# A change to a kernel

A Trainium2 kernel in raw Bass. Each change is traced through the code before it is run; then its result is given, and at the end why.

## The inputs

From the reference program:

~~~python
D_MODEL = 1024
BATCH = 1
SEQ = 1024
DEPTH = 1
DEC_BATCH = 1
DEC_SEQ = 32
PAST_LEN = 1024
CHUNK = 64
HEAD_DIM = 64
H_A = 8
H_B = 8
KV_B = 2
G_B = H_B // KV_B
H_IDX = 8
D_IDX = 64
TOPK_MAX = 256
LEFT_CHUNKS = 8
A_WIN = LEFT_CHUNKS * CHUNK
REL_CLIP = 128
N_BUCKETS = 32
T5_MAX_DIST = 128
D_FF = -(-8 * D_MODEL // (3 * 256)) * 256
Q_BLOCK = 128
EPS = 1e-6
NEG = -1e30
WA = H_A * HEAD_DIM
WB = H_B * HEAD_DIM
WKVB = KV_B * HEAD_DIM
SPLITS = [WA, WA, WA, WB, WKVB, WKVB, H_IDX * D_IDX, D_IDX, H_IDX]
D_IN = sum(SPLITS)
IDX_SCALE = (H_IDX ** -0.5) * (D_IDX ** -0.5)
kernel_name = 'hybrid_chunkband_dsa_stream_step'
_drawn_inputs = setup_inputs
def setup_inputs(seed: int = 0) -> dict:
    key = jax.random.key(seed)
    ks = jax.random.split(key, 24)
    def nrm(k, shape, s):
        return jax.random.normal(k, shape, jnp.float32) * s
    a_cache = min(A_WIN, PAST_LEN)
    return {
        'x_prompt': nrm(ks[0], (BATCH, SEQ, D_MODEL), 1.0),
        'x_sample': nrm(ks[1], (DEC_BATCH, DEC_SEQ, D_MODEL), 1.0),
        'cache_a_k': nrm(ks[2], (DEPTH, DEC_BATCH, a_cache, H_A, HEAD_DIM), 1.0),
        'cache_a_v': nrm(ks[3], (DEPTH, DEC_BATCH, a_cache, H_A, HEAD_DIM), 1.0),
        'cache_b_k': nrm(ks[4], (DEPTH, DEC_BATCH, PAST_LEN, KV_B, HEAD_DIM), 1.0),
        'cache_b_v': nrm(ks[5], (DEPTH, DEC_BATCH, PAST_LEN, KV_B, HEAD_DIM), 1.0),
        'cache_b_kidx': nrm(ks[6], (DEPTH, DEC_BATCH, PAST_LEN, D_IDX), 1.0),
        'c_prompt': nrm(ks[7], (BATCH, D_MODEL), 1.0),
        'c_sample': nrm(ks[8], (DEC_BATCH, D_MODEL), 1.0),
        'w_ada': nrm(ks[9], (DEPTH, D_MODEL, 6 * D_MODEL), 0.3 * D_MODEL ** -0.5),
        'b_ada': nrm(ks[10], (DEPTH, 6 * D_MODEL), 0.01),
        'g_mix_pre': 1.0 + nrm(ks[11], (DEPTH, D_MODEL), 0.01),
        'g_mix_post': 1.0 + nrm(ks[12], (DEPTH, D_MODEL), 0.01),
        'w_in': nrm(ks[13], (DEPTH, D_MODEL, D_IN), D_MODEL ** -0.5),
        'w_out': nrm(ks[14], (DEPTH, WA + WB, D_MODEL), (WA + WB) ** -0.5),
        'rel_bias_a': nrm(ks[15], (DEPTH, H_A, 2 * REL_CLIP + 1), 0.5),
        't5_bias': nrm(ks[16], (N_BUCKETS, H_B), 0.5),
        'g_ffn_pre': 1.0 + nrm(ks[17], (DEPTH, D_MODEL), 0.01),
        'g_ffn_post': 1.0 + nrm(ks[18], (DEPTH, D_MODEL), 0.01),
        'w_gate': nrm(ks[19], (DEPTH, D_MODEL, D_FF), D_MODEL ** -0.5),
        'w_up': nrm(ks[20], (DEPTH, D_MODEL, D_FF), D_MODEL ** -0.5),
        'w_down': nrm(ks[21], (DEPTH, D_FF, D_MODEL), D_FF ** -0.5),
    }
def setup_inputs(seed=0):
    import zlib
    import numpy as np
    out = dict(_drawn_inputs(seed))
    spreads = {}
    factors = {'g_mix_pre': 3.063, 'g_mix_post': 8.0, 'g_ffn_pre': 8.0, 'g_ffn_post': 8.0}
    for name, (base, spread) in spreads.items():
        noise = np.random.default_rng([zlib.crc32(name.encode()), seed]).standard_normal(out[name].shape)
        drawn = base * np.exp(spread * noise) if base else spread * noise
        out[name] = __import__('jax').numpy.asarray(drawn.astype(out[name].dtype))
    for name, factor in factors.items():
        out[name] = (out[name] * factor).astype(out[name].dtype)
    return out
~~~

## The kernel

This version passes the check below. Parts that the changes do not touch are left out, as marked.

~~~python
import math
from contextlib import ExitStack
import numpy as np
import concourse.bass as bass
from concourse import mybir
F32 = mybir.dt.float32
I32 = mybir.dt.int32
ALU = mybir.AluOpType
ACT = mybir.ActivationFunctionType
AX = mybir.AxisListType
P = 128
D = 1024
KT = D // P
SEQ, DEC, PAST = 1024, 32, 1024
NT = SEQ // P + 1
SAMPLE = NT - 1
NTOK = SEQ + DEC
CHUNK, HD, HEADS = 64, 64, 8
# ... lines 19 to 22 left out
DFF = 2816
FT = DFF // P
DIN = 2888
EPS = 1e-6
BIG = 1e30
IDX_SCALE = (8 ** -0.5) * (64 ** -0.5)
NAT_W = 840
STRIP_A, STRIP_B = 768, 384
# ... lines 31 to 37 stand in the diff
R_LO, R_HI, R_MID, R_CNT, R_P, R_NP = 376, 384, 392, 400, 408, 416
R_NM, R_SUM, R_RINV = 424, 440, 456
R_SSM, R_RM, R_SSY, R_RY, R_SSF, R_RF = 472, 484, 496, 508, 520, 532
R_HALF, R_NSURE, R_NEED, R_TMP = 544, 545, 546, 548
R_M01 = 560
QA, QB, QI = 1024, 5248, 9472
KA, KB, KI = 13696, 17920, 20032
# ... lines 45 to 47 left out
HT = 36840
X = 45288
def rows_of(t):
    return DEC if t == SAMPLE else P
def first_key(t):
    return max(0, P * t - WIN)
def width_a(t):
    return WIN + DEC if t == SAMPLE else P * (t + 1) - first_key(t)
def width_b(t):
    return PAST + DEC if t == SAMPLE else P * (t + 1)
def score_at(t):
    return X + sum(width_b(s) for s in range(2, t))
def pieces(lo, hi, step):
    out = []
    while lo < hi:
        e = min(hi, (lo // step + 1) * step)
        out.append((lo, e))
        lo = e
    return out
def ring_plan(width, lag_ot, lag_w):
    units = [(t, h) for t in range(NT) for h in range(HEADS)]
    last = len(units) + 24
    plan = []
    for s in range(last):
# ... lines 72 to 75 left out
            items += [("T", u, b, min(4, blocks - b)) for b in range(0, blocks, 4)]
        for t in range(NT):
            if s == 8 * t + 8 + lag_ot:
                items.append(("O", t))
            if lag_w and s in (8 * t + 8 + lag_w, 8 * t + 9 + lag_w):
                items.append(("W", t, s - (8 * t + 8 + lag_w)))
        plan.append(items)
# ... lines 83 to 89 stand in the diff
        d_strip_b = nc.dram_tensor("scratch_strip_b", [HEADS, P, STRIP_B], F32, kind="Internal").ap()
        d_y = nc.dram_tensor("scratch_y", [NTOK, D], F32, kind="Internal").ap()
# ... lines 92 to 106 stand in the diff
        transposed(**S)
# ... lines 108 to 117 stand in the diff
    x_in = [sem(f"x_in{i}") for i in range(5)]
    ada_in = [sem(f"ada_in{i}") for i in range(3)]
    wnat_in = ctx.wnat_in = sem("wnat_in")
    silu_done, ada_mm, ada_row = sem("silu_done"), sem("ada_mm"), sem("ada_row")
    ss_zero, ss_done, var_done, rstd_done, xn_done = (sem(n) for n in (
        "ss_zero", "ss_done", "var_done", "rstd_done", "xn_done"))
    ident_done, strip_mm, strip_done, strip_out = (sem(n) for n in (
        "ident_done", "strip_mm", "strip_done", "strip_out"))
    ada_out, mod_in, mod_done = sem("ada_out"), sem("mod_in"), sem("mod_done")
    x_at = [KA + D * t for t in range(NT)]
    tab_a, strip_a, tab_b, hot_b, strip_b = (CA + 7168, HT + 6144, CA + 7456, CA + 7472, HT + 6912)
    junk = X + 6144
    def x_sem(t):
        return x_in[4 if t == SAMPLE else t // 2]
    with nc.Block() as block:
        @block.sync
        def _(sp):
            sp.dma_start(T3(R_C, 2, KT)[:, 0, :], ins["c_prompt"][0].rearrange("(p t) -> p t", t=KT)).then_inc(c_in, 16)
            sp.dma_start(T3(R_C, 2, KT)[:, 1, :], ins["c_sample"][0].rearrange("(p t) -> p t", t=KT)).then_inc(c_in, 16)
            xp = ins["x_prompt"][0].rearrange("(t p) d -> p t d", p=P)
            for c in range(12):
                if c >= 3:
                    sp.wait_ge(ada_mm, c - 2)
                sp.dma_start(T3(QA + 4096 * (c % 3), KT, 512), w_ada[:, :, 512 * c:512 * c + 512]).then_inc(ada_in[c % 3], 16)
                if c == 1:
                    sp.dma_start(T(HT, 6 * D, 2), ins["b_ada"][0].partition_broadcast(2)).then_inc(b_in, 16)
                if 2 <= c < 6:
                    i = c - 2
                    sp.dma_start(T3(x_at[2 * i], 2, D), xp[:, 2 * i:2 * i + 2, :]).then_inc(x_in[i], 16)
                if c == 6:
                    sp.dma_start(T(x_at[SAMPLE], D, DEC), ins["x_sample"][0]).then_inc(x_in[4], 16)
            w_in = ins["w_in"][0].rearrange("(t p) n -> p t n", p=P)
# ... lines 150 to 180 left out
        def _(act):
# ... lines 182 to 184 left out
            for t in range(NT):
# ... lines 186 to 189 left out
                nc.scalar.activation(T(junk, D, r), T(x_at[t], D, r), ACT.Square,
                                     accum_out=T(R_SS + t, 1, r)).then_inc(ss_done, 1)
        @block.tensor
        def _(pe):
# ... lines 194 to 197 left out
            for c in range(12):
# ... lines 199 to 202 left out
                for k in range(KT):
                    mm = nc.tensor.matmul(B(c % 2, 512, 2), T3(R_SC, KT, 2)[:, k, :], w[:, k, :],
# ... lines 205 to 207 left out
        def _(dve):
            nc.vector.memset(T(R_SS, NT), 1.0).then_inc(ss_zero, 1)
            dve.wait_ge(tab_in, 48)
            tab = T(tab_a, 2 * REL + 1, HEADS)
            nc.vector.tensor_scalar(T(strip_a, 511, HEADS), view(tab, [[0, 511]], 2 * REL), -1.0, None, ALU.mult).then_inc(strip_done, 1)
            nc.vector.tensor_scalar(T(strip_a + 511, 257, HEADS), view(tab, [[-1, 257]], 2 * REL), -1.0, None, ALU.mult).then_inc(strip_done, 1)
            dve.wait_ge(strip_mm, 1)
            nc.vector.tensor_scalar(T(strip_b, STRIP_B, HEADS), B(7, STRIP_B, HEADS), -1.0, None, ALU.mult).then_inc(strip_done, 1)
            dve.wait_ge(b_in, 16)
            def ada_rows(c):
                dve.wait_ge(ada_mm, c + 1)
                nc.vector.tensor_tensor(T(X + 512 * c, 512, 2), B(c % 2, 512, 2), T(HT + 512 * c, 512, 2), ALU.add).then_inc(ada_row, 1)
            for c in range(8):
                ada_rows(c)
            dve.wait_ge(ss_done, NT)
            nc.vector.tensor_scalar(T(R_RSTD, NT), T(R_SS, NT), 1.0 / D, EPS, ALU.mult, ALU.add).then_inc(var_done, 1)
            dve.wait_ge(rstd_done, 1)
            for t in range(NT):
                r = rows_of(t)
                nc.vector.tensor_scalar(T(x_at[t], D, r), T(x_at[t], D, r), T(R_RSTD + t, 1, r), None, ALU.mult).then_inc(xn_done, 1)
# ... lines 228 to 230 left out
            for i in range(2):
                for c in range(2):
                    nc.vector.scalar_tensor_tensor(T(R_SCALE + 16 * i + 8 * c, KT), T(R_MOD + 32 * i + 16 + 8 * c, KT), 1.0,
                                                   T(R_G + 8 * i, KT), ALU.add, ALU.mult).then_inc(mod_done, 1)
def turn_pe(nc, pe, turned, ht_act, ht_dve, x_at, T, B, ident):
    for j in range(17):
        if j >= 4:
            pe.wait_ge(ht_dve if j % 2 else ht_act, (j - 4) // 2 + 1)
# ... lines 239 to 248 stand in the diff
        scale = T(R_SCALE + 16 * mod + 8 * cond + ct, 1)
        shift = T(R_MOD + 32 * mod + 8 * cond + ct, 1)
        if odd:
            return nc.vector.tensor_scalar(out, src, scale, shift, ALU.mult, ALU.add)
        return nc.scalar.activation(out, src, ACT.Identity, bias=shift, scale=scale)
    for j in range(odd, 17, 2):
# ... lines 255 to 264 stand in the diff
    nat_mm, nat_act, nat_dve, wi_done = sem("nat_mm"), sem("nat_act"), sem("nat_dve"), sem("wi_done")
    doubled = sem("doubled")
    k_turned, k_act, k_dve, stored = sem("k_turned"), sem("k_act"), sem("k_dve"), sem("stored_nat")
    wb_in = ctx.wb_in = [sem(f"wb_in{i}") for i in range(4)]
# ... lines 269 to 274 stand in the diff
        def _(sp):
            for m in range(4):
# ... lines 277 to 283 stand in the diff
            wn = T3(CA, KT, NAT_W)
            for t in range(NT):
                r = rows_of(t)
                b0 = 0 if t % 2 else 6
                if t >= 2:
                    pe.wait_ge(nat_dve, t - 1)
                    pe.wait_ge(nat_act, t - 1)
                for bank, lo, n in ((b0, 0, 512), (b0 + 1, 512, NAT_W - 512)):
                    for k in range(KT):
                        mm = nc.tensor.matmul(B(bank, n, r), T(HT + NTOK * k + P * t, r), wn[:, k, lo:lo + n],
                                              start=(k == 0), stop=(k == KT - 1))
                mm.then_inc(nat_mm, 1)
            pe.wait_ge(doubled, 2 * NT)
            for j, (which, dst, t0, n) in enumerate(k_units):
                if j >= 4:
                    pe.wait_ge(k_dve if j % 2 else k_act, (j - 4) // 2 + 1)
                for i in range(n):
                    r = rows_of(t0 + i)
                    mm = nc.tensor.transpose(B(2 + j % 4, r, c0=P * i), T(twice + 384 * (t0 + i) + P * which, P, r), ident[0:r, 0:r])
                mm.then_inc(k_turned, 1)
        def k_read(eng, odd, done):
            for j in range(odd, len(k_units), 2):
                col, dst, t0, n = k_units[j]
                w = DEC if t0 == SAMPLE else P * n
                eng.wait_ge(k_turned, j + 1)
                copy = nc.vector.tensor_copy if odd else nc.scalar.copy
# ... lines 310 to 316 stand in the diff
                nc.scalar.copy(T(NAT + NAT_W * t + 512, NAT_W - 512, r), B(1 if t % 2 else 7, NAT_W - 512, r)).then_inc(nat_act, 1)
# ... lines 318 to 324 stand in the diff
                nc.vector.tensor_copy(T(NAT + NAT_W * t, 512, r), B(0 if t % 2 else 6, 512, r)).then_inc(nat_dve, 1)
                dve.wait_ge(nat_act, t + 1)
                to = T(twice + 384 * t, 1, r)
                nc.vector.tensor_copy(view(to, [[P, 2], [HD, 2], [1, HD]]),
                                      view(T(NAT + NAT_W * t + N_KB, 1, r), [[HD, 2], [0, 2], [1, HD]])).then_inc(doubled, 1)
                nc.vector.tensor_copy(view(to, [[HD, 2], [1, HD]], 256),
                                      view(T(NAT + NAT_W * t + N_KI, 1, r), [[0, 2], [1, HD]])).then_inc(doubled, 1)
            dve.wait_ge(nat_act, NT)
            nc.vector.tensor_scalar(T3(R_WI, NT, HEADS)[:, 0:SAMPLE, :], view(T(NAT + N_WI, 1), [[NAT_W, SAMPLE], [1, HEADS]]),
                                    IDX_SCALE, None, ALU.mult).then_inc(wi_done, 1)
            nc.vector.tensor_scalar(T(R_WI + HEADS * SAMPLE, HEADS, DEC), T(NAT + NAT_W * SAMPLE + N_WI, HEADS, DEC),
                                    IDX_SCALE, None, ALU.mult).then_inc(wi_done, 1)
            k_read(dve, 1, k_dve)
        @block.gpsimd
        def _(pool):
            pool.wait_ge(nat_dve, NT)
            pool.wait_ge(nat_act, NT)
            nat = T3(NAT, NT, NAT_W)
            small = nat[0:DEC, SAMPLE, :]
            def flat(ap, heads=True):
                return ap[0, 0].rearrange("s h d -> s (h d)") if heads else ap[0, 0]
            for dst, src in (
                (flat(outs["b_k_p"]).rearrange("(t p) c -> p t c", p=P), nat[:, 0:SAMPLE, N_KB:N_KB + 128]),
                (flat(outs["b_v_p"]).rearrange("(t p) c -> p t c", p=P), nat[:, 0:SAMPLE, N_VB:N_VB + 128]),
                (flat(outs["b_i_p"], False).rearrange("(t p) c -> p t c", p=P), nat[:, 0:SAMPLE, N_KI:N_KI + HD]),
                (flat(outs["a_v_p"]).rearrange("(t p) c -> p t c", p=P), nat[:, 4:SAMPLE, 0:512]),
                (flat(outs["b_k_s"]), small[:, N_KB:N_KB + 128]),
                (flat(outs["b_v_s"]), small[:, N_VB:N_VB + 128]),
# ... lines 353 to 360 left out
M_DST = [KA, QA, QB, QI]
WB = X
def load_wb(nc, sp, ins, m, T3):
    w_in = ins["w_in"][0].rearrange("(t p) n -> p t n", p=P)
    col = M_SRC[m // 4] + P * (m % 4)
    return sp.dma_start(T3(WB + D * (m % 4), KT, P), w_in[:, :, col:col + P])
def transposed(ctx, nc, ins, outs, sem, T, T3, B, view, ident, **_):
# ... lines 368 to 375 left out
    with nc.Block() as block:
# ... lines 377 to 392 left out
        def _(pe):
            for m in range(16):
# ... lines 395 to 399 left out
                for i, (lo, n) in enumerate(((0, 512), (512, 512), (SEQ, DEC))):
                    for k in range(KT):
                        mm = nc.tensor.matmul(B(3 * (m % 2) + i, n), w[:, k, :], T(HT + NTOK * k + lo, n),
                                              start=(k == 0), stop=(k == KT - 1))
                mm.then_inc(proj_mm, 1)
                if m < len(aux):
                    kind, a, half = aux[m]
                    if m >= 2:
                        pe.wait_ge(aux_read, m - 1)
                    bank = 6 + m % 2
                    if kind == "ka":
                        pe.wait_ge(ka_in, 16)
                        for i in range(4):
                            mm = nc.tensor.transpose(B(bank, P, c0=P * i), T(kat + 512 * i + P * a, P), ident)
                    elif kind in ("kb", "ki"):
                        pe.wait_ge(*((kb_in, 64) if kind == "kb" else (ki_in, 32)))
                        for i in range(4):
                            at = kbt + 256 * (4 * half + i) + P * a if kind == "kb" else kit + P * (4 * half + i)
                            mm = nc.tensor.transpose(B(bank, P, c0=P * i), T(at, P), ident)
                    else:
# ... lines 420 to 422 left out
                        for c in range(4):
                            mm = nc.tensor.transpose(B(bank, P, r, c0=P * c), T(KA + NTOK * c + P * a, r), ident)
                    mm.then_inc(aux_turned, 1)
        @block.scalar
        def _(act):
            for m in range(16):
                scale = -HD ** -0.5 if 4 <= m < 12 else 1.0
                dst = M_DST[m // 4] + NTOK * (m % 4)
# ... lines 431 to 434 left out
        def _(dve):
            for m in range(16):
                scale = -HD ** -0.5 if 4 <= m < 12 else 1.0
                dst = M_DST[m // 4] + NTOK * (m % 4)
                dve.wait_ge(proj_mm, m + 1)
                nc.vector.tensor_scalar(T(dst + 512, 512), B(3 * (m % 2) + 1, 512), scale, None, ALU.mult).then_inc(proj_dve, 1)
                if m < len(aux):
                    kind, a, half = aux[m]
                    dve.wait_ge(aux_turned, m + 1)
                    bank = 6 + m % 2
# ... lines 445 to 457 left out
    ctx.v_in = sem("v_in")
    return ctx.v_in
BIAS_A, BIAS_B = HT, HT + 5120
def indexer(ctx, nc, ins, outs, sem, T, T3, B, view, ident, d_strip_a, d_strip_b, **_):
# ... lines 462 to 465 left out
    def bank(u):
        return 3 * (u % 2)
    with nc.Block() as block:
# ... lines 469 to 483 left out
        def _(pe):
            for u, (t, h) in enumerate(units):
                r, p0 = rows_of(t), HD * (h % 2)
# ... lines 487 to 489 left out
                for lo, hi in pieces(0, width_b(t), 512):
                    k = T((KI if t < SAMPLE else KIC if lo < PAST else KI + SEQ - PAST) + lo, hi - lo, HD, p0)
                    mm = nc.tensor.matmul(B(bank(u), hi - lo, r, c0=lo), q, k, start=True, stop=True)
# ... lines 493 to 522 left out
W_OUT = [KA + D * i for i in range(4)] + [CA + D * i for i in range(4)]
XB, G1, G1S, MB, JUNK = [HT, HT + 1024], HT + 2048, HT + 3072, HT + 4096, HT + 7168
ONAT = X + 7392
SCR = [X + 5280, X + 5280 + 1056]
def attention(band, ctx, nc, ins, outs, sem, T, T3, B, view, ident, d_ada, d_y, **_):
# ... lines 528 to 553 left out
        p0 = HD * (h % 2)
# ... lines 555 to 578 left out
    g1_done, ssm_done, varm, rm_done, m_scaled, y_done, ssy_done = (sem(f"{x}_{n}") for x in (
        "g1_done", "ssm", "varm", "rm", "m_scaled", "y_done", "ssy"))
    y_out = [sem(f"y_out{i}_{n}") for i in range(2)]
    bis = sem(f"bis_{n}")
    with nc.Block() as block:
# ... lines 584 to 600 left out
        def _(pe):
# ... lines 602 to 616 left out
            for s in range(steps):
# ... lines 618 to 633 left out
                for j, it in enumerate(plan[s]):
# ... lines 635 to 638 left out
                    if it[0] == "T":
# ... lines 640 to 643 left out
                        for i in range(nb):
                            k = block_rows(t, b0 + i)
                            mm = nc.tensor.transpose(B(bank, r, k, c0=P * i), T(pbuf[u % 3] + P * (b0 + i), k, r), ident[0:r, 0:r])
# ... lines 647 to 650 left out
                    elif it[0] == "O":
# ... lines 652 to 654 left out
                        for c in range(4):
                            mm = nc.tensor.transpose(B(bank, r, c0=P * c), T(ONAT + P * c, P, r), ident[0:r, 0:r])
                        mm.then_inc(ring_mm, 1)
                    else:
                        _, t, half = it
# ... lines 660 to 662 left out
                        for c in range(8):
                            o = T((QA if c < 4 else QB) + NTOK * (c % 4) + P * t, r)
                            mm = nc.tensor.matmul(B(bank, 512, r), o, T(W_OUT[c] + 512 * half, 512), start=(c == 0), stop=(c == 7))
# ... lines 666 to 668 left out
        def read_item(eng, name, q):
            it = items[q]
            bank = 4 + q % 2
            eng.wait_ge(ring_mm, q + 1)
            copy = nc.scalar.copy if name == "a" else nc.vector.tensor_copy
            done = ring_act if name == "a" else ring_dve
            if it[0] == "T":
# ... lines 676 to 683 left out
                dst, src = T(pts[i % 4], 512), B(bank, 512)
# ... lines 685 to 694 left out
            else:
                _, t, half = it
# ... lines 697 to 730 left out
        def _(dve):
# ... lines 732 to 736 left out
            def bisect(i, part):
                lo, hi, mid, cnt, p, np_ = (T(a, 7) for a in (R_LO, R_HI, R_MID, R_CNT, R_P, R_NP))
# ... lines 739 to 771 left out
            for s in range(steps):
# ... lines 773 to 789 left out
                for t in range(NT):
                    r = rows_of(t)
                    if s == 8 * t + 8 + 3:
# ... lines 793 to 798 left out
                        nc.vector.tensor_tensor(T3(ONAT, 8, HD, r), B(6 + t % 2, 512, r).rearrange("p (h d) -> p h d", h=8),
                                                view(T(R_RINV + 8 * (t % 2), 1, r), [[1, 8], [0, HD]]), ALU.mult).then_inc(o_read, 1)
                    if not band and s == 8 * t + 8 + 11:
                        dve.wait_ge(ssm_done, t + 1)
                        nc.vector.tensor_scalar(T(R_RM + t, 1, r), T(R_SSM + t, 1, r), 1.0 / D, EPS, ALU.mult, ALU.add).then_inc(varm, 1)
                        dve.wait_ge(rm_done, t + 1)
                        nc.vector.scalar_tensor_tensor(T(MB, D, r), T(MB, D, r), T(R_RM + t, 1, r), T(G1 if t < SAMPLE else G1S, D, r),
                                                       ALU.mult, ALU.mult).then_inc(m_scaled, 1)
# ... lines 807 to 812 left out
                elif s % 8 == 4 and s // 8 + 4 <= SAMPLE:
                    select(s // 8 + 4)
        @block.gpsimd
        def _(pool):
            if band:
                return
            for t in range(NT):
                r = rows_of(t)
# ... lines 821 to 823 left out
                pool.wait_ge(xb_in[t % 2], 16 * (t // 2 + 1))
                nc.gpsimd.tensor_tensor(T(XB[t % 2], D, r), T(XB[t % 2], D, r), T(MB, D, r), ALU.add).then_inc(y_done, 1)
                pool.wait_ge(y_done, t + 1)
                pool.wait_ge(ssy_done, t + 1)
                pool.dma_start(d_y[P * t:P * t + r, :], T(XB[t % 2], D, r)).then_inc(y_out[t % 2], 16)
            pool.wait_ge(y_out[0], 16 * (NT // 2 + 1))
# ... lines 830 to 854 stand in the diff
            nc.gpsimd.tensor_tensor(T(R_RY, SAMPLE), T(R_RY, SAMPLE), view(T(R_HALF, 1), [[0, SAMPLE]]), ALU.pow).then_inc(ry_done, 1)
            nc.gpsimd.tensor_tensor(T(R_RY + SAMPLE, 1, DEC), T(R_RY + SAMPLE, 1, DEC), T(R_HALF, 1, DEC), ALU.pow).then_inc(ry_done, 1)
# ... lines 857 to 866 stand in the diff
            nc.vector.tensor_scalar(T(R_RY + SAMPLE, 1, DEC), T(R_SSY + SAMPLE, 1, DEC), 1.0 / D, EPS, ALU.mult, ALU.add).then_inc(vary, 1)
            dve.wait_ge(ry_done, 2)
# ... lines 869 to 1005 stand in the diff
            for t in range(NT):
                r = rows_of(t)
# ... lines 1008 to 1014 stand in the diff
            for t in range(NT):
                r = rows_of(t)
# ... lines 1017 to 1028 stand in the diff
                dve.wait_ge(ssf_done, t + 1)
                nc.vector.tensor_scalar(T(R_RF + t, 1, r), T(R_SSF + t, 1, r), 1.0 / D, EPS, ALU.mult, ALU.add).then_inc(varf, 1)
# ... lines 1031 to 1037 stand in the diff
            for t in range(NT):
                r = rows_of(t)
                pool.wait_ge(varf, t + 1)
# ... lines 1041 to 1047 stand in the diff
    for m in range(STRIP_B):
        rel = m - 255
        n = abs(rel)
        big = exact + int(np.float32(math.log(max(n, 1) / exact)) / np.float32(math.log(128 / exact)) * (half - exact)) if n >= exact else 0
        hot[(half if rel > 0 else 0) + (n if n < exact else min(big, half - 1)), m] += 1.0
        hot[half - 1, m] -= 1.0
    return hot
INPUTS = ["x_prompt", "x_sample", "cache_a_k", "cache_a_v", "cache_b_k", "cache_b_v", "cache_b_kidx",
          "c_prompt", "c_sample", "w_ada", "b_ada", "g_mix_pre", "g_mix_post", "w_in", "w_out", "rel_bias_a",
          "t5_bias", "g_ffn_pre", "g_ffn_post", "w_gate", "w_up", "w_down"]
OUTPUTS = [("y_p", (1, SEQ, D)), ("y_s", (1, DEC, D)),
           ("a_k_p", (1, 1, WIN, 8, HD)), ("a_v_p", (1, 1, WIN, 8, HD)),
           ("b_k_p", (1, 1, SEQ, 2, HD)), ("b_v_p", (1, 1, SEQ, 2, HD)), ("b_i_p", (1, 1, SEQ, HD)),
           ("a_k_s", (1, 1, WIN, 8, HD)), ("a_v_s", (1, 1, WIN, 8, HD)),
           ("b_k_s", (1, 1, DEC, 2, HD)), ("b_v_s", (1, 1, DEC, 2, HD)), ("b_i_s", (1, 1, DEC, HD))]
def kernel(**inputs):
# ... lines 1064 to 1068 left out
    ins = {k: nc.dram_tensor(f"in_{k}", a.shape, mybir.dt.from_np(a.dtype), kind="ExternalInput").ap() for k, a in arrays.items()}
    outs = {k: nc.dram_tensor(f"out_{k}", shape, F32, kind="ExternalOutput").ap() for k, shape in OUTPUTS}
    build(nc, ins, outs)
    r = run_bass_kernel_spmd(nc, [{f"in_{k}": a for k, a in arrays.items()}], core_ids=[0])
    return tuple(r.results[0][f"out_{k}"] for k, _ in OUTPUTS)
~~~

## The check

Each version is built for the chip and then run in the instruction-level simulator with its race detector on. The run must end, and the outputs must be finite and agree with the reference within bounds. A version can fail by a data race, a semaphore race, a deadlock, NaN or inf, wrong values, a read of memory that it has not written, or a refusal by the build. The simulator fills memory that was never written with NaN and refuses most reads of bytes that still belong to an earlier tile.

## Change 1, to the kernel above

~~~diff
--- before.py
+++ after.py
@@ -31,7 +31,8 @@
 BISECTIONS = 24
 C_QA, C_KA, C_VA, C_QB, C_KB, C_VB, C_QI, C_KI = 0, 512, 1024, 1536, 2048, 2176, 2304, 2816
 N_VA, N_KB, N_VB, N_KI, N_WI = 0, 512, 640, 768, 832
-ARENA = 53200
+FR = mybir.dt.float32r
+SMALL, ARENA = 1024, 53200
 IDENT = 0
 R_C, R_SC, R_SS, R_RSTD = 128, 144, 160, 176
 R_MOD, R_G, R_SCALE, R_WI = 192, 256, 272, 304
@@ -83,7 +84,9 @@
     return units, plan
 def build(nc, ins, outs):
     with ExitStack() as ctx:
-        arena = ctx.enter_context(nc.sbuf_tensor("arena", [P, ARENA], F32))
+        small = ctx.enter_context(nc.sbuf_tensor("small", [P, SMALL], F32))
+        mixer = ExitStack()
+        arena = mixer.enter_context(nc.sbuf_tensor("arena", [P, ARENA - SMALL], F32))
         ps = ctx.enter_context(nc.psum_tensor("ps", [P, 4096], F32))
         d_ada = nc.dram_tensor("scratch_ada", [2, 6 * D], F32, kind="Internal").ap()
         d_strip_a = nc.dram_tensor("scratch_strip_a", [HEADS, P, STRIP_A], F32, kind="Internal").ap()
@@ -92,15 +95,17 @@
         def sem(name):
             return ctx.enter_context(nc.semaphore(name))
         def T(off, n, rows=P, p0=0):
-            return arena[p0:p0 + rows, off:off + n]
+            if off < SMALL:
+                return small[p0:p0 + rows, off:off + n]
+            return arena[p0:p0 + rows, off - SMALL:off - SMALL + n]
         def T3(off, a, b, rows=P, p0=0):
-            return arena[p0:p0 + rows, off:off + a * b].rearrange("p (a b) -> p a b", a=a)
+            return T(off, a * b, rows, p0).rearrange("p (a b) -> p a b", a=a)
         def B(bank, n, rows=P, p0=0, c0=0):
             return ps[p0:p0 + rows, bank * 512 + c0:bank * 512 + c0 + n]
         def view(ap, dims, shift=0):
             return bass.AP(ap.tensor, ap.offset + shift, [ap.ap[0]] + dims)
         ident = T(IDENT, P)
-        S = dict(ctx=ctx, nc=nc, ins=ins, outs=outs, arena=arena, ps=ps, sem=sem, T=T, T3=T3, B=B,
+        S = dict(ctx=ctx, nc=nc, ins=ins, outs=outs, ps=ps, sem=sem, T=T, T3=T3, B=B,
                  view=view, ident=ident, d_ada=d_ada, d_strip_a=d_strip_a, d_strip_b=d_strip_b, d_y=d_y)
         conditioning(**S)
         natural(**S)
@@ -108,10 +113,13 @@
         indexer(**S)
         attention(band=True, **S)
         attention(band=False, **S)
-        ffn_input(**S)
-        gate_up(**S)
-        down(**S)
-        result(**S)
+        mixer.close()
+        with nc.sbuf_tensor("hidden", [P, FT * NTOK], F32) as hidden:
+            with (nc.sbuf_tensor("h_hi", [P, KT * NTOK], FR) as h_hi, nc.sbuf_tensor("h_lo", [P, KT * NTOK], FR) as h_lo):
+                ffn_input(hidden=hidden, h_hi=h_hi, h_lo=h_lo, **S)
+                gate_up(hidden=hidden, h_hi=h_hi, h_lo=h_lo, **S)
+            down(hidden=hidden, **S)
+            result(hidden=hidden, **S)
 def conditioning(ctx, nc, ins, outs, sem, T, T3, B, view, ident, d_ada, d_strip_a, d_strip_b, **_):
     w_ada = ins["w_ada"][0].rearrange("(p t) n -> p t n", t=KT)
     c_in, b_in, tab_in = sem("c_in"), sem("b_in"), sem("tab_in")
@@ -239,10 +247,10 @@
         if j < 16:
             ct, half = j // 2, j % 2
             for i in range(4):
-                mm = nc.tensor.transpose(B(2 + j % 4, P, c0=P * i), T(x_at[4 * half + i] + P * ct, P), ident)
+                mm = nc.tensor.transpose(B(2 + j % 4, P, c0=P * i), x_at(4 * half + i, P * ct), ident)
         else:
             for ct in range(KT):
-                mm = nc.tensor.transpose(B(2 + j % 4, DEC, c0=DEC * ct), T(x_at[SAMPLE] + P * ct, P, DEC), ident[0:DEC, 0:DEC])
+                mm = nc.tensor.transpose(B(2 + j % 4, DEC, c0=DEC * ct), x_at(SAMPLE, P * ct), ident[0:DEC, 0:DEC])
         mm.then_inc(turned, 1)
 def turn_read(nc, eng, odd, turned, done, dest, mod, T, B):
     def one(out, src, cond, ct):
@@ -255,10 +263,10 @@
         eng.wait_ge(turned, j + 1)
         if j < 16:
             ct, half = j // 2, j % 2
-            one(T(dest + NTOK * ct + 512 * half, 512), B(2 + j % 4, 512), 0, ct).then_inc(done, 1)
+            one(dest(ct, 512 * half, 512), B(2 + j % 4, 512), 0, ct).then_inc(done, 1)
         else:
             for ct in range(KT):
-                one(T(dest + NTOK * ct + SEQ, DEC), B(2 + j % 4, DEC, c0=DEC * ct), 1, ct).then_inc(done, 1)
+                one(dest(ct, SEQ, DEC), B(2 + j % 4, DEC, c0=DEC * ct), 1, ct).then_inc(done, 1)
 HT_ACT, HT_DVE = 8 + KT, 8
 def natural(ctx, nc, ins, outs, sem, T, T3, B, view, ident, **_):
     turned, ht_act, ht_dve = sem("turned"), sem("ht_act"), sem("ht_dve")
@@ -269,6 +277,8 @@
     x_at = [KA + D * t for t in range(NT)]
     k_units = [(i, d, t0, n) for i, d in ((0, KB), (1, KB + NTOK), (2, KI))
                for t0, n in ((0, 4), (4, 4), (SAMPLE, 1))]
+    def ht_at(ct, lo, n):
+        return T(HT + NTOK * ct + lo, n)
     twice = X + 4096
     with nc.Block() as block:
         @block.sync
@@ -277,7 +287,7 @@
                 load_wb(nc, sp, ins, m, T3).then_inc(wb_in[m % 4], 16)
         @block.tensor
         def _(pe):
-            turn_pe(nc, pe, turned, ht_act, ht_dve, x_at, T, B, ident)
+            turn_pe(nc, pe, turned, ht_act, ht_dve, lambda t, c: T(KA + D * t + c, P, rows_of(t)), T, B, ident)
             pe.wait_ge(ht_act, HT_ACT)
             pe.wait_ge(ht_dve, HT_DVE)
             pe.wait_ge(ctx.wnat_in, 48)
@@ -310,7 +320,7 @@
                 copy(T(dst + P * t0, w), B(2 + j % 4, w)).then_inc(done, 1)
         @block.scalar
         def _(act):
-            turn_read(nc, act, 0, turned, ht_act, HT, 0, T, B)
+            turn_read(nc, act, 0, turned, ht_act, ht_at, 0, T, B)
             for t in range(NT):
                 r = rows_of(t)
                 act.wait_ge(nat_mm, t + 1)
@@ -318,7 +328,7 @@
             k_read(act, 0, k_act)
         @block.vector
         def _(dve):
-            turn_read(nc, dve, 1, turned, ht_dve, HT, 0, T, B)
+            turn_read(nc, dve, 1, turned, ht_dve, ht_at, 0, T, B)
             for t in range(NT):
                 r = rows_of(t)
                 dve.wait_ge(nat_mm, t + 1)
@@ -830,25 +840,26 @@
             pool.wait_ge(y_out[1], 16 * (NT // 2))
 def ps_cols(B, col, n, r):
     return B(0, n, r, c0=col)
-H2 = QA
-WG = H2 + KT * NTOK
-GU = WG + 4 * 2048
-YT = GU + FT * NTOK
-SG = 50112
-WD = YT
-WG_BUFS = 2
-def ffn_input(ctx, nc, ins, outs, sem, T, T3, B, view, ident, d_y, **_):
+NCH = 3
+CH = NTOK // NCH
+TERMS = ((0, 0), (0, 1), (1, 0))
+def ffn_input(ctx, nc, ins, outs, sem, T, T3, B, view, ident, d_y, hidden, h_hi, h_lo, **_):
     y_in = [sem(f"y_in{i}") for i in range(3)]
     vary, ry_done, yn_done = sem("vary"), sem("ry_done"), sem("yn_done")
-    turned, h2_act, h2_dve = sem("turned2"), sem("h2_act"), sem("h2_dve")
-    y_at = [YT + D * t for t in range(NT)]
+    turned, h2_act, h2_dve, cut_hi, cut_lo = (sem(x) for x in ("turned2", "h2_act", "h2_dve", "cut_hi_h", "cut_lo_h"))
+    h2 = D * NT
+    def y_at(t, c=0, n=D):
+        return hidden[0:rows_of(t), D * t + c:D * t + c + n]
+    def h_at(ct, lo, n):
+        return hidden[:, h2 + NTOK * ct + lo:h2 + NTOK * ct + lo + n]
     with nc.Block() as block:
         @block.sync
         def _(sp):
             yp = d_y[0:SEQ, :].rearrange("(t p) d -> p t d", p=P)
+            yt = hidden[:, 0:SEQ // P * D].rearrange("p (t d) -> p t d", d=D)
             for i in range(2):
-                sp.dma_start(T3(y_at[4 * i], 4, D), yp[:, 4 * i:4 * i + 4, :]).then_inc(y_in[i], 16)
-            sp.dma_start(T(y_at[SAMPLE], D, DEC), d_y[SEQ:NTOK, :]).then_inc(y_in[2], 16)
+                sp.dma_start(yt[:, 4 * i:4 * i + 4, :], yp[:, 4 * i:4 * i + 4, :]).then_inc(y_in[i], 16)
+            sp.dma_start(y_at(SAMPLE), d_y[SEQ:NTOK, :]).then_inc(y_in[2], 16)
         @block.gpsimd
         def _(pool):
             pool.wait_ge(vary, 2)
@@ -857,10 +868,14 @@
         @block.tensor
         def _(pe):
             pe.wait_ge(yn_done, NT)
-            turn_pe(nc, pe, turned, h2_act, h2_dve, y_at, T, B, ident)
+            turn_pe(nc, pe, turned, h2_act, h2_dve, lambda t, c: y_at(t, c, P), T, B, ident)
         @block.scalar
         def _(act):
-            turn_read(nc, act, 0, turned, h2_act, H2, 1, T, B)
+            turn_read(nc, act, 0, turned, h2_act, h_at, 1, T, B)
+            act.wait_ge(h2_act, HT_ACT)
+            act.wait_ge(h2_dve, HT_DVE)
+            for ct in range(KT):
+                nc.scalar.copy(h_hi[:, NTOK * ct:NTOK * (ct + 1)], h_at(ct, 0, NTOK)).then_inc(cut_hi, 1)
         @block.vector
         def _(dve):
             nc.vector.tensor_scalar(T(R_RY, SAMPLE), T(R_SSY, SAMPLE), 1.0 / D, EPS, ALU.mult, ALU.add).then_inc(vary, 1)
@@ -869,137 +884,170 @@
             for t in range(NT):
                 r = rows_of(t)
                 dve.wait_ge(y_in[2 if t == SAMPLE else t // 4], 16)
-                nc.vector.tensor_scalar(T(y_at[t], D, r), T(y_at[t], D, r), T(R_RY + t, 1, r), None, ALU.mult).then_inc(yn_done, 1)
-            turn_read(nc, dve, 1, turned, h2_dve, H2, 1, T, B)
-CHUNKS = ((0, 512), (512, 512), (SEQ, DEC))
-def gate_up(ctx, nc, ins, outs, sem, T, T3, B, view, ident, arena, **_):
-    wg_in = [sem(f"wg_in{i}") for i in range(2)]
-    gate_mm, up_mm, silu_done, gu_done = sem("gate_mm"), sem("up_mm"), sem("silu_ffn"), sem("gu_done")
-    w_gate = ins["w_gate"][0].rearrange("(t p) n -> p t n", p=P)
-    w_up = ins["w_up"][0].rearrange("(t p) n -> p t n", p=P)
-    sg = [SG, SG + NTOK]
-    with nc.Block() as block:
+                nc.vector.tensor_scalar(y_at(t), y_at(t), T(R_RY + t, 1, r), None, ALU.mult).then_inc(yn_done, 1)
+            turn_read(nc, dve, 1, turned, h2_dve, h_at, 1, T, B)
+            for ct in range(KT):
+                dve.wait_ge(cut_hi, ct + 1)
+                cols = slice(NTOK * ct, NTOK * (ct + 1))
+                nc.vector.tensor_tensor(h_lo[:, cols], h_at(ct, 0, NTOK), h_hi[:, cols].bitcast(F32), ALU.subtract).then_inc(cut_lo, 1)
+def gate_up(ctx, nc, ins, outs, sem, T, T3, B, view, ident, hidden, h_hi, h_lo, **_):
+    w_in = [sem("w_gate_in"), sem("w_up_in")]
+    cut_hi, cut_lo = [sem("gate_hi"), sem("up_hi")], [sem("gate_lo"), sem("up_lo")]
+    mm_done = [sem("gate_mm"), sem("up_mm")]
+    silu_done, gu_done = sem("silu_ffn"), sem("gu_done")
+    w_dram = [ins[x][0].rearrange("(t p) n -> p t n", p=P) for x in ("w_gate", "w_up")]
+    with ExitStack() as own:
+        raw = [own.enter_context(nc.sbuf_tensor(f"gu_raw{i}", [P, D], F32)) for i in range(2)]
+        cut = [[own.enter_context(nc.sbuf_tensor(f"gu_{x}{i}", [P, D], FR)) for x in ("hi", "lo")] for i in range(2)]
+        sg = own.enter_context(nc.sbuf_tensor("silu_gate", [P, NTOK], F32))
+        block = own.enter_context(nc.Block())
         @block.sync
         def _(sp):
-            def load(f, e):
-                for i, w in enumerate((w_gate, w_up)):
-                    sp.dma_start(T3(WG + 2048 * e + 1024 * i, KT, P), w[:, :, bass.ds(f * P, P)]).then_inc(wg_in[e], 16)
-            load(0, 0)
-            load(1, 1)
-            with sp.Fori(1, FT // 2) as i:
-                for e in range(2):
-                    sp.wait_ge(up_mm, 2 * i - 1 + e)
-                    load(2 * i + e, e)
-        def pe_tile(pe, e, before):
-            for i, (bank0, done) in enumerate(((0, gate_mm), (3, up_mm))):
-                if before is not None:
-                    pe.wait_ge((silu_done, gu_done)[i], before[i])
-                for c, (lo, n) in enumerate(CHUNKS):
-                    for k in range(KT):
-                        mm = nc.tensor.matmul(B(bank0 + c, n), T3(WG + 2048 * e + 1024 * i, KT, P)[:, k, :], T(H2 + NTOK * k + lo, n),
-                                              start=(k == 0), stop=(k == KT - 1))
-                mm.then_inc(done, 1)
+            def load(i, f):
+                sp.dma_start(raw[i][:, :].rearrange("p (t n) -> p t n", t=KT), w_dram[i][:, :, bass.ds(f * P, P)]).then_inc(w_in[i], 16)
+            for i in range(2):
+                load(i, 0)
+            with sp.Fori(1, FT) as f:
+                for i in range(2):
+                    sp.wait_ge(cut_lo[i], f)
+                    load(i, f)
         @block.tensor
         def _(pe):
-            pe.wait_ge(wg_in[0], 32)
-            pe_tile(pe, 0, None)
-            pe.wait_ge(wg_in[1], 32)
-            pe_tile(pe, 1, (1, 1))
-            with pe.Fori(1, FT // 2) as i:
-                for e in range(2):
-                    pe.wait_ge(wg_in[e], 32 * i + 32)
-                    pe_tile(pe, e, (2 * i + e, 2 * i + e))
+            def tile(f, peeled):
+                for i in range(2):
+                    pe.wait_ge(cut_lo[i], f + 1)
+                    if not peeled:
+                        pe.wait_ge((silu_done, gu_done)[i], f)
+                    for c in range(NCH):
+                        for k in range(KT):
+                            for n, (a, b) in enumerate(TERMS):
+                                h = (h_hi, h_lo)[b]
+                                mm = nc.tensor.matmul(B(3 * i + c, CH), cut[i][a][:, P * k:P * k + P],
+                                                      h[:, NTOK * k + CH * c:NTOK * k + CH * (c + 1)],
+                                                      start=(k == 0 and n == 0), stop=(k == KT - 1 and n == 2))
+                    mm.then_inc(mm_done[i], 1)
+            tile(0, True)
+            with pe.Fori(1, FT) as f:
+                tile(f, False)
         @block.scalar
         def _(act):
-            def tile(e, f, peeled):
-                act.wait_ge(gate_mm, f + 1)
+            def cut_weights(i, f, peeled):
+                act.wait_ge(w_in[i], 16 * f + 16)
                 if not peeled:
-                    act.wait_ge(gu_done, f - 1)
-                nc.scalar.activation(T(sg[e], SEQ), B(0, SEQ), ACT.Silu)
-                nc.scalar.activation(T(sg[e] + SEQ, DEC), B(2, DEC), ACT.Silu).then_inc(silu_done, 1)
-            tile(0, 0, True)
-            tile(1, 1, True)
-            with act.Fori(1, FT // 2) as i:
-                for e in range(2):
-                    tile(e, 2 * i + e, False)
+                    act.wait_ge(mm_done[i], f)
+                nc.scalar.copy(cut[i][0][:, :], raw[i][:, :]).then_inc(cut_hi[i], 1)
+            def silu(f, peeled):
+                act.wait_ge(mm_done[0], f + 1)
+                if not peeled:
+                    act.wait_ge(gu_done, f)
+                for c in range(NCH):
+                    a = nc.scalar.activation(sg[:, CH * c:CH * (c + 1)], B(c, CH), ACT.Silu)
+                a.then_inc(silu_done, 1)
+            cut_weights(0, 0, True)
+            cut_weights(1, 0, True)
+            silu(0, True)
+            with act.Fori(1, FT) as f:
+                cut_weights(0, f, False)
+                cut_weights(1, f, False)
+                silu(f, False)
         @block.vector
         def _(dve):
-            def tile(e, f):
+            def cut_weights(i, f, peeled):
+                dve.wait_ge(cut_hi[i], f + 1)
+                nc.vector.tensor_tensor(cut[i][1][:, :], raw[i][:, :], cut[i][0][:, :].bitcast(F32), ALU.subtract).then_inc(cut_lo[i], 1)
+            def product(f):
                 dve.wait_ge(silu_done, f + 1)
-                dve.wait_ge(up_mm, f + 1)
-                nc.vector.tensor_tensor(arena[:, bass.ds(GU + f * NTOK, SEQ)], T(sg[e], SEQ), B(3, SEQ), ALU.mult)
-                nc.vector.tensor_tensor(arena[:, bass.ds(GU + SEQ + f * NTOK, DEC)], T(sg[e] + SEQ, DEC), B(5, DEC), ALU.mult).then_inc(gu_done, 1)
-            with dve.Fori(0, FT // 2) as i:
-                for e in range(2):
-                    tile(e, 2 * i + e)
-def down(ctx, nc, ins, outs, sem, T, T3, B, view, ident, arena, **_):
-    wd_in = [sem(f"wd_in{i}") for i in range(2)]
-    dn_mm, dn_act, dn_dve = sem("dn_mm"), sem("dn_act"), sem("dn_dve")
-    w_down = ins["w_down"][0].rearrange("(t p) n -> p t n", p=P)
-    wd = [WD, WD + FT * P]
-    with nc.Block() as block:
+                dve.wait_ge(mm_done[1], f + 1)
+                for c in range(NCH):
+                    a = nc.vector.tensor_tensor(hidden[:, bass.ds(f * NTOK + CH * c, CH)], sg[:, CH * c:CH * (c + 1)], B(3 + c, CH), ALU.mult)
+                a.then_inc(gu_done, 1)
+            cut_weights(0, 0, True)
+            cut_weights(1, 0, True)
+            with dve.Fori(1, FT) as f:
+                cut_weights(0, f, False)
+                product(f - 1)
+                cut_weights(1, f, False)
+            product(FT - 1)
+def down(ctx, nc, ins, outs, sem, T, T3, B, view, ident, hidden, **_):
+    groups = ((0, 1), (1, 2), (2, 4), (4, 7), (7, 12), (12, 17), (17, FT))
+    wd_in = [sem(f"wd_in{i}") for i in range(len(groups))]
+    cut_hi, cut_lo, slab_mm = sem("slab_hi"), sem("slab_lo"), sem("slab_mm")
+    dn_read = [sem("dn_read_low"), sem("dn_read_high")]
+    with ExitStack() as own:
+        wd = own.enter_context(nc.sbuf_tensor("w_down_all", [P, FT * D], F32))
+        w_cut = [[own.enter_context(nc.sbuf_tensor(f"wd_{x}{i}", [P, D], FR)) for x in ("hi", "lo")] for i in range(2)]
+        a_cut = [[own.enter_context(nc.sbuf_tensor(f"a_{x}{i}", [P, CH], FR)) for x in ("hi", "lo")] for i in range(2)]
+        block = own.enter_context(nc.Block())
+        def a_src(k, c):
+            return hidden[:, bass.ds(c * CH + NTOK * k, CH)]
         @block.sync
         def _(sp):
-            for e in range(2):
-                sp.dma_start(T3(wd[e], FT, P), w_down[:, :, P * e:P * e + P]).then_inc(wd_in[e], 16)
-            with sp.Fori(1, KT // 2) as i:
-                for e in range(2):
-                    sp.wait_ge(dn_mm, 2 * i - 1 + e)
-                    sp.dma_start(T3(wd[e], FT, P), w_down[:, :, bass.ds((2 * i + e) * P, P)]).then_inc(wd_in[e], 16)
-        def pe_tile(pe, e):
-            for c, (lo, n) in enumerate(CHUNKS):
-                for k in range(FT):
-                    mm = nc.tensor.matmul(B(3 * e + c, n), T3(wd[e], FT, P)[:, k, :], T(GU + NTOK * k + lo, n),
-                                          start=(k == 0), stop=(k == FT - 1))
-            mm.then_inc(dn_mm, 1)
+            for i, (a, b) in enumerate(groups):
+                sp.dma_start(wd[:, D * a:D * b].rearrange("p (k n) -> p k n", n=D),
+                             ins["w_down"][0][P * a:P * b, :].rearrange("(k p) n -> p k n", p=P)).then_inc(wd_in[i], 16)
         @block.tensor
         def _(pe):
-            for e in range(2):
-                pe.wait_ge(wd_in[e], 16)
-                pe_tile(pe, e)
-            with pe.Fori(1, KT // 2) as i:
-                for e in range(2):
-                    pe.wait_ge(wd_in[e], 16 * i + 16)
-                    pe.wait_ge(dn_act, 4 * i - 2 + 2 * e)
-                    pe.wait_ge(dn_dve, 2 * i - 1 + e)
-                    pe_tile(pe, e)
+            with pe.Fori(0, NCH) as c:
+                for k in range(FT):
+                    pe.wait_ge(cut_lo, c * FT + (k + 1))
+                    for m in range(KT):
+                        if k == 0 and m % 4 == 0:
+                            pe.wait_ge(dn_read[m // 4], c * 4)
+                        for n, (a, b) in enumerate(TERMS):
+                            mm = nc.tensor.matmul(B(m, CH), w_cut[k % 2][a][:, P * m:P * m + P], a_cut[k % 2][b][:, :],
+                                                  start=(k == 0 and n == 0), stop=(k == FT - 1 and n == 2))
+                    mm.then_inc(slab_mm, 1)
         @block.scalar
         def _(act):
-            with act.Fori(0, KT // 2) as i:
-                for e in range(2):
-                    act.wait_ge(dn_mm, 2 * i + e + 1)
-                    nc.scalar.copy(arena[:, bass.ds(H2 + (2 * i + e) * NTOK, 512)], B(3 * e, 512)).then_inc(dn_act, 1)
-                    nc.scalar.copy(arena[:, bass.ds(H2 + SEQ + (2 * i + e) * NTOK, DEC)], B(3 * e + 2, DEC)).then_inc(dn_act, 1)
+            with act.Fori(0, NCH) as c:
+                for k in range(FT):
+                    act.wait_ge(wd_in[next(i for i, (a, b) in enumerate(groups) if a <= k < b)], 16)
+                    if k >= 2:
+                        act.wait_ge(slab_mm, c * FT + (k - 1))
+                    nc.scalar.copy(w_cut[k % 2][0][:, :], wd[:, D * k:D * k + D]).then_inc(cut_hi, 1)
+                    nc.scalar.copy(a_cut[k % 2][0][:, :], a_src(k, c)).then_inc(cut_hi, 1)
         @block.vector
         def _(dve):
-            with dve.Fori(0, KT // 2) as i:
-                for e in range(2):
-                    dve.wait_ge(dn_mm, 2 * i + e + 1)
-                    nc.vector.tensor_copy(arena[:, bass.ds(H2 + 512 + (2 * i + e) * NTOK, 512)], B(3 * e + 1, 512)).then_inc(dn_dve, 1)
-def result(ctx, nc, ins, outs, sem, T, T3, B, view, ident, d_ada, d_y, **_):
+            with dve.Fori(0, NCH) as c:
+                for k in range(FT):
+                    dve.wait_ge(cut_hi, c * (2 * FT) + (2 * k + 2))
+                    nc.vector.tensor_tensor(a_cut[k % 2][1][:, :], a_src(k, c), a_cut[k % 2][0][:, :].bitcast(F32), ALU.subtract)
+                    nc.vector.tensor_tensor(w_cut[k % 2][1][:, :], wd[:, D * k:D * k + D], w_cut[k % 2][0][:, :].bitcast(F32),
+                                            ALU.subtract).then_inc(cut_lo, 1)
+                dve.wait_ge(slab_mm, c * FT + FT)
+                for m in range(KT):
+                    nc.vector.tensor_scalar(hidden[:, bass.ds(c * CH + NTOK * m, CH)], B(m, CH), 1.0, None,
+                                            ALU.mult).then_inc(dn_read[m // 4], 1)
+def result(ctx, nc, ins, outs, sem, T, T3, B, view, ident, d_ada, d_y, hidden, **_):
     y_in = [sem(f"yr_in{i}") for i in range(3)]
     g_in, g_done, f_turned, ssf_done, varf, rf_done, f_scaled, y_done, y_out = (sem(x) for x in (
         "g2_in", "g2_done", "f_turned", "ssf", "varf", "rf", "f_scaled", "yf_done", "yf_out"))
+    GU = KT * NTOK
     y_at = [GU + D * t for t in range(NT)]
-    G2, G2S, GP = GU + 9216, GU + 10240, GU + 11264
-    junk, fs = [GU + 12288, GU + 13312], [GU + 14336, GU + 15360, GU + 16384]
+    own = ExitStack()
+    more = own.enter_context(nc.sbuf_tensor("result_work", [P, 8 * D], F32))
+    G2, G2S, GP, junk, fs = 0, D, 2 * D, (3 * D, 4 * D), (5 * D, 6 * D, 7 * D)
+    def R(off, n, rows=P):
+        return more[0:rows, off:off + n]
+    def Y(off, n, rows=P):
+        return hidden[0:rows, off:off + n]
     def bank(t):
         return 2 * (t % 4)
     with nc.Block() as block:
         @block.sync
         def _(sp):
-            sp.dma_start(T(G2, D), d_ada[0, 5 * D:6 * D].partition_broadcast(P)).then_inc(g_in, 16)
-            sp.dma_start(T(G2S, D, DEC), d_ada[1, 5 * D:6 * D].partition_broadcast(DEC)).then_inc(g_in, 16)
-            sp.dma_start(T(GP, D), ins["g_ffn_post"][0].partition_broadcast(P)).then_inc(g_in, 16)
+            sp.dma_start(R(G2, D), d_ada[0, 5 * D:6 * D].partition_broadcast(P)).then_inc(g_in, 16)
+            sp.dma_start(R(G2S, D, DEC), d_ada[1, 5 * D:6 * D].partition_broadcast(DEC)).then_inc(g_in, 16)
+            sp.dma_start(R(GP, D), ins["g_ffn_post"][0].partition_broadcast(P)).then_inc(g_in, 16)
             yp = d_y[0:SEQ, :].rearrange("(t p) d -> p t d", p=P)
             for i in range(2):
-                sp.dma_start(T3(y_at[4 * i], 4, D), yp[:, 4 * i:4 * i + 4, :]).then_inc(y_in[i], 16)
-            sp.dma_start(T(y_at[SAMPLE], D, DEC), d_y[SEQ:NTOK, :]).then_inc(y_in[2], 16)
+                sp.dma_start(Y(y_at[4 * i], 4 * D).rearrange("p (t d) -> p t d", d=D), yp[:, 4 * i:4 * i + 4, :]).then_inc(y_in[i], 16)
+            sp.dma_start(Y(y_at[SAMPLE], D, DEC), d_y[SEQ:NTOK, :]).then_inc(y_in[2], 16)
             for t in range(NT):
                 r = rows_of(t)
                 sp.wait_ge(y_done, t + 1)
                 dst = outs["y_p"][0][P * t:P * t + P, :] if t < SAMPLE else outs["y_s"][0]
-                sp.dma_start(dst, T(y_at[t], D, r)).then_inc(y_out, 16)
+                sp.dma_start(dst, Y(y_at[t], D, r)).then_inc(y_out, 16)
             sp.wait_ge(y_out, 16 * NT)
         @block.tensor
         def _(pe):
@@ -1008,7 +1056,7 @@
                 if t >= 4:
                     pe.wait_ge(f_scaled, t - 3)
                 for c in range(KT):
-                    mm = nc.tensor.transpose(B(bank(t) + c // 4, P, r, c0=P * (c % 4)), T(H2 + NTOK * c + P * t, r), ident)
+                    mm = nc.tensor.transpose(B(bank(t) + c // 4, P, r, c0=P * (c % 4)), Y(NTOK * c + P * t, r), ident)
                 mm.then_inc(f_turned, 1)
         @block.scalar
         def _(act):
@@ -1017,12 +1065,12 @@
                 act.wait_ge(f_turned, t + 1)
                 if t >= 2:
                     act.wait_ge(ssf_done, t - 1)
-                nc.scalar.activation(T(junk[t % 2], D, r), B(bank(t), D, r), ACT.Square, accum_out=T(R_SSF + t, 1, r)).then_inc(ssf_done, 1)
+                nc.scalar.activation(R(junk[t % 2], D, r), B(bank(t), D, r), ACT.Square, accum_out=T(R_SSF + t, 1, r)).then_inc(ssf_done, 1)
         @block.vector
         def _(dve):
             dve.wait_ge(g_in, 48)
-            nc.vector.tensor_tensor(T(G2, D), T(G2, D), T(GP, D), ALU.mult).then_inc(g_done, 1)
-            nc.vector.tensor_tensor(T(G2S, D, DEC), T(G2S, D, DEC), T(GP, D, DEC), ALU.mult).then_inc(g_done, 1)
+            nc.vector.tensor_tensor(R(G2, D), R(G2, D), R(GP, D), ALU.mult).then_inc(g_done, 1)
+            nc.vector.tensor_tensor(R(G2S, D, DEC), R(G2S, D, DEC), R(GP, D, DEC), ALU.mult).then_inc(g_done, 1)
             dve.wait_ge(g_done, 2)
             for t in range(NT):
                 r = rows_of(t)
@@ -1031,7 +1079,7 @@
                 dve.wait_ge(rf_done, t + 1)
                 if t >= 3:
                     dve.wait_ge(y_done, t - 2)
-                nc.vector.scalar_tensor_tensor(T(fs[t % 3], D, r), B(bank(t), D, r), T(R_RF + t, 1, r), T(G2 if t < SAMPLE else G2S, D, r),
+                nc.vector.scalar_tensor_tensor(R(fs[t % 3], D, r), B(bank(t), D, r), T(R_RF + t, 1, r), R(G2 if t < SAMPLE else G2S, D, r),
                                                ALU.mult, ALU.mult).then_inc(f_scaled, 1)
         @block.gpsimd
         def _(pool):
@@ -1041,7 +1089,8 @@
                 nc.gpsimd.tensor_tensor(T(R_RF + t, 1, r), T(R_RF + t, 1, r), T(R_HALF, 1, r), ALU.pow).then_inc(rf_done, 1)
                 pool.wait_ge(f_scaled, t + 1)
                 pool.wait_ge(y_in[2 if t == SAMPLE else t // 4], 16)
-                nc.gpsimd.tensor_tensor(T(y_at[t], D, r), T(y_at[t], D, r), T(fs[t % 3], D, r), ALU.add).then_inc(y_done, 1)
+                nc.gpsimd.tensor_tensor(Y(y_at[t], D, r), Y(y_at[t], D, r), R(fs[t % 3], D, r), ALU.add).then_inc(y_done, 1)
+    own.close()
 def t5_onehot():
     half, exact = BUCKETS // 2, BUCKETS // 4
     hot = np.zeros((BUCKETS, STRIP_B), np.float32)
~~~

### Trace

1. The hunks in order.
 - Constants: float32r alias `FR`, `SMALL = 1024`.
 - `build`: `arena` splits into `small` (1024) and `arena` (52176), the latter closed before the FFN. `hidden` (FT*NTOK) and `h_hi`/`h_lo` (KT*NTOK, FR) come after.
 - `T`, `T3`: choose the tensor by offset. `S` drops `arena`.
 - `turn_pe`, `turn_read`: take callables; `natural` passes a lambda and `ht_at`.
 - `ffn_input`: y and h2 live in `hidden`; new semaphores `cut_hi_h`, `cut_lo_h`.
 - `gate_up`: `raw`, `cut`, `sg`, banks 0-5, chunks of 352, three-term products, one f per trip.
 - `down`: whole `w_down` resident, double-buffered `w_cut`/`a_cut`, 8 banks, loop over 3 chunks, `slab_mm`, `dn_read`.
 - `result`: `more` (8*D) and `hidden` replace arena offsets.

2. Space. `small` is 4096 B and `hidden` is 23232*4 = 92928 B.
 - `gate_up`: adding `h_hi`+`h_lo` 67584, `raw` 8192, `cut` 16384, `sg` 4224 gives 193408 B.
 - `down`: 4096 + 92928 + wd 90112 + `w_cut` 16384 + `a_cut` 4*352*4 = 5632 gives 209152 B.
 - The usable limit is about 208 KiB, as the Trainium skill's SBUF page has it. The spare is about 3,700 B, and the old arena of 212800 B was larger. It fits.

3. Does `T` split any operand wrongly? Printed small offsets run from IDENT to `R_M01 = 560`, and QA = 1024 becomes arena column 0. `view` uses `ap.tensor` and `ap.ap[0]`, so its partition step follows the chosen tensor. The extent used at R_M01 is in lines left out. No printed access crosses 1024.

4. `natural`: `x_at(4*half+i, P*ct)` gives `T(KA + D*t + c, P, rows_of(t))`, the former address. `ht_at(ct, 512*half, 512)` gives HT + NTOK*ct + 512*half, and the sample gives HT + NTOK*ct + 1024. Both equal the old expressions.

5. `ffn_input`. y occupies 0 to 9216, and h2 occupies 9216 to 17664, below 23232. For `h2_act`, even j contributes 8 + 8 = 16 = HT_ACT; odd j gives 8 = HT_DVE. ACT waits for both before `nc.scalar.copy(h_hi[...], h_at(ct, 0, NTOK))`, so every element of h2 is complete. DVE waits `cut_hi >= ct+1`, which carries that order on, then writes `h_lo`. All of `h_hi` and `h_lo` is written before `gate_up`, whose block follows this one.

6. Operand legality. Both matmul operands are FR, both are written by ACT or DVE with an FR output, and PSUM stays F32. A chunk of 352 columns stays inside a 512-column bank. The subtractions read through `bitcast(F32)` of equal size. The skill gives no further rule for float32r matmuls. hi*hi + hi*lo + lo*hi drops only lo*lo, so accuracy should hold if the write rounds.

7. `gate_up` loads. For f = 1, SP waits `cut_lo[i] >= 1`, which follows both readers of `raw[i]` at f = 0: the ACT copy through `cut_hi`, and the DVE subtraction itself. ACT waits `w_in[i] >= 16f+16`: 32 at f = 1, 352 at f = 21. Load f is issued only after load f-1 was awaited, so completions do not mix.

8. `gate_up` buffers. ACT overwrites `cut[i][0]` after `mm_done[i] >= f`, meaning tile f-1 has been read. DVE overwrites the low half after `cut_hi[i] >= f+1`, which inherits that wait. PE waits `silu_done >= f` before banks 0-2 and `gu_done >= f` before banks 3-5. `sg` is rewritten after `gu_done >= f`.

9. Does `gate_up` block? At f = 1: ACT cuts gate after mm_done[0] = 1 and up after mm_done[1] = 1. DVE cuts gate, then product(0) needs silu_done 1 and mm_done[1] 1, both reached. Then gu_done = 1 releases up tile 1 and silu(1). Trip 10 has the same shape. After f = 21 the trailing `product(FT - 1)` needs silu_done 22 and mm_done[1] 22. No cycle.

10. `down`, first pass, c = 0. The seven groups have separate semaphores and cover 0 to 22. ACT at k = 0 and 1 fills `w_cut[0]` and `w_cut[1]`. At k = 2 it waits `slab_mm >= 1`, so slab 0 has been read before buffer 0 is overwritten. At k = 11 it waits 10 (slab 9, same parity). At k = 21 it waits 20, so slab 19 is done. Within one pass the double buffer is correct.

11. `down`, the turn from c = 0 to c = 1. Which wait protects buffer 0 here? Its last use in pass 0 is slab 20, complete when `slab_mm` is 21. ACT's code at k = 0 is `act.wait_ge(wd_in[...], 16)`, already true, then `if k >= 2:`, which emits no slab wait, then `nc.scalar.copy(w_cut[k % 2][0][:, :], wd[:, D * k:D * k + D])`. The highest value ACT has awaited is 20. Slab 20's matmuls read `w_cut[0][0]` and `a_cut[0][0]`, and nothing orders them with these copies.

12. Could another wait stand in?
 - `wd_in` is incremented only by loads in pass 0 and carries nothing about PE.
 - ACT waits on no `dn_read`, `cut_lo` or `cut_hi`. The DVE wait `slab_mm >= c*FT + FT` holds DVE only, and the `dn_read` waits hold PE only.
 - `act.Fori` is a loop on one engine, as the separate loops with different bounds in `gate_up` show; nothing printed makes its trip boundary a meeting of engines. The skill says the engines are independent processors ordered only by semaphores.

 The suspicion stands. At k = 1 of c = 1 the same gap exists for `w_cut[1]` and `a_cut[1]` against slab 21, which needs 22.

13. Is the overlap real in time? ACT is released for k = 21 when slab 19 finishes, makes two copies (1024 and 352 columns), and goes straight to c = 1, k = 0. By then PE has started at most slabs 20 and 21, 24 matmuls each of 352 columns: several microseconds for slab 20. ACT's two copies take about 1.5 µs by the ScalarE timing. The overwrite falls inside slab 20's reads. DVE is exposed too: its k = 20 and k = 21 subtractions read the hi buffers, with no ordering against the new copies.

14. Other parts of `down`. DVE writes the lo buffers of pass 1 only after `slab_mm >= 22`, so those are safe. Its readout writes `hidden` at c*352 + 1056*m, only columns of chunk c, while ACT reads chunk c+1: disjoint. PE waits `dn_read[0] >= 4c` and `dn_read[1] >= 4c` before reusing banks 0-3 and 4-7. Those close.

15. `result`. y sits at 8448 to 17664 in `hidden`, past the 8 output tiles. `more` holds offsets 0 to 8192 for G2, G2S, GP, two junk and three fs areas. Each has its old semaphores. Nothing new is open.

16. Weighing. Space, addresses, `ffn_input` and `gate_up` close. The fault is the missing reuse wait on ACT at k = 0 and 1 when c is 1 or 2: ACT writes to `w_cut[0][0]` unordered with PE reads of slab 20. No semaphore path exists on any schedule, so the race detector should report it before wrong outputs are compared. A build refusal over float32r is a smaller possibility. The forecast is a data race in `down`.

Verdict before the run: it fails with a data race (chance of passing: 5 in 100).

### Result

The version failed with a data race.

~~~text
RaceCondition: Single-core race (core 0)
WRITE(wd_hi0) without proper synchronization with prior op READ(wd_hi0) which is PE instruction #6426, but this WRITE is only synchronized with PE instructions through #6424.
Prior Instruction I-8534 :  PE Matmult out=[dt.float32@ps_set:[[4096, 128], [1, 352]]] in=[dt.float32r@a_lo0_set:[[352, 128], [1, 352]], dt.float32r@wd_hi0_set:[[1024, 128], [1, 128]]] start_tensor_calc=False stop_tensor_calc=False tile_size=(128, 128) tile_position=(0, 0) 
Current Instruction I-8594 : ACT TensorCopy wait:S[wd_in0]>=16 out=[dt.float32r@wd_hi0_set:[[1024, 128], [1, 1024]]] in=[dt.float32@w_down_all_set:[[22528, 128], [1, 1024]]]  update:S[slab_hi]++1
~~~

## Trying a fix

Step 11 found it: `wd_hi0` is `w_cut[0][0]`, instruction I-8594 is ACT's copy at c = 1, k = 0, and PE #6426 is slab 20's last reader, beyond the #6424 that ACT is ordered after. Both k = 0 and k = 1 need a `slab_mm` wait.

~~~diff
--- before.py
+++ after.py
@@ -1003,6 +1003,5 @@
                 for k in range(FT):
                     act.wait_ge(wd_in[next(i for i, (a, b) in enumerate(groups) if a <= k < b)], 16)
-                    if k >= 2:
-                        act.wait_ge(slab_mm, c * FT + (k - 1))
+                    act.wait_ge(slab_mm, c * FT + max(k - 1, 0))
                     nc.scalar.copy(w_cut[k % 2][0][:, :], wd[:, D * k:D * k + D]).then_inc(cut_hi, 1)
                     nc.scalar.copy(a_cut[k % 2][0][:, :], a_src(k, c)).then_inc(cut_hi, 1)
~~~

At k = 0 and 1 ACT now waits for 22c slabs: nothing in pass 0, then 22 and 44. That covers slabs 20 and 21, and through `cut_lo` the DVE reads of the high buffers. PE reaches those counts without any copy of the next pass, so no cycle forms. Space is unchanged. What remains is whatever the race hid, chiefly the accuracy of the float32r products and the code in `result`. Chance of passing: 88 in 100.

The patched version passed the check.

The pass confirms that the missing `slab_mm` wait was the fault; nothing here ran on a chip. The patch cures it and keeps the change. At k = 0 it awaits 22, one slab more than buffer 0 needs, and gives up the overlap of that refill with slab 21. "PE #6426 is slab 20's last reader" is false: the message shows the hi-lo term, and at two past #6424 it stands near that slab's start.

## Why change 1 failed

The rule comes from the code and the message: the writer of a reused buffer must be ordered after the buffer's last readers, also across the trips of an outer loop. Before the change, each reload in `down` by SP first awaited `dn_mm` at `2 * i - 1 + e`, with two peeled loads before the loop. A chip could take wrong weights into slab 20's products, so harm is possible there (not run).

The trace in hindsight. Step 11 decided it. Step 12 has one wrong support: "the separate loops with different bounds in `gate_up`". All four engine loops of this version are `Fori(1, FT)`; only the removed code had a DVE loop from 0 beside others from 1. The conclusion that no other wait orders ACT holds without it.

The patched version settles in the build and the simulator the doubts about space, float32r legality and accuracy, and the `gate_up` handshakes. The DVE exposure of step 13 is gone as well: awaiting 22 implies `cut_lo` reached 22, hence the subtractions of k = 20 and k = 21 are done.

To carry over. When a double-buffered loop is nested in an outer runtime loop, check that the "first trips need no wait" exemption applies only to the first outer pass, or that another wait orders the writer after the earlier pass's readers. Compute the awaited count at k = 0 and 1 of the second pass against the last readers of the first.
